# A change to a kernel

A Trainium2 kernel in Tile for eight cores. Each change is traced through the code before it is run; then its result is given, and at the end why.

## The reference

~~~python
import jax, jax.numpy as jnp
from jax import lax
import numpy as np
D_MODEL = 1024
BATCH = 1
SEQ = 2048
DEPTH = 1
CHUNK = 64
N_MIXERS = 3
N_HEADS = 16
HEAD_DIM = D_MODEL // N_HEADS
Q_BLOCK = 128
SG_CHUNK = 128
SG_WIDTH = D_MODEL
SG_GROUPS = 8
SG_GROUP_DIM = SG_WIDTH // SG_GROUPS
CONV_WIDTH = 31
D_FF = 4 * D_MODEL
N_A = (DEPTH + 2) // N_MIXERS
N_B = (DEPTH + 1) // N_MIXERS
N_C = DEPTH // N_MIXERS
EPS = 1e-6
kernel_name = "chunk_causal_hybrid_fox_gmlp_conformer"
def rms_norm(x, g):
    xf = x.astype(jnp.float32)
    y = xf * lax.rsqrt(jnp.mean(xf * xf, axis=-1, keepdims=True) + EPS)
    return (y * g.astype(jnp.float32)).astype(x.dtype)
def layer_norm(x, g, b):
    xf = x.astype(jnp.float32)
    mu = jnp.mean(xf, axis=-1, keepdims=True)
    xc = xf - mu
    y = xc * lax.rsqrt(jnp.mean(xc * xc, axis=-1, keepdims=True) + EPS)
    return (y * g.astype(jnp.float32) + b.astype(jnp.float32)).astype(x.dtype)
def fox_mixer(h, w_in, b_f, q_g, k_g, w_out):
    B, S, D = h.shape
    proj = h @ w_in
    q, k, v, f_pre = jnp.split(proj, [D, 2 * D, 3 * D], axis=-1)
    q = rms_norm(q.reshape(B, S, N_HEADS, HEAD_DIM), q_g)
    k = rms_norm(k.reshape(B, S, N_HEADS, HEAD_DIM), k_g)
    v = v.reshape(B, S, N_HEADS, HEAD_DIM)
    log_f = jax.nn.log_sigmoid(f_pre.astype(jnp.float32) + b_f.astype(jnp.float32))
    F = jnp.cumsum(log_f, axis=1).transpose(0, 2, 1)
    nb = S // Q_BLOCK
    qb = q.reshape(B, nb, Q_BLOCK, N_HEADS, HEAD_DIM).swapaxes(0, 1)
    Fq = F.reshape(B, N_HEADS, nb, Q_BLOCK).transpose(2, 0, 1, 3)
    k_pos = jnp.arange(S)
    scale = HEAD_DIM ** -0.5
    def block(args):
        q_i, F_i, b_i = args
        logits = (jnp.einsum('bqhd,bkhd->bhqk', q_i, k).astype(jnp.float32) * scale
                  + (F_i[..., :, None] - F[..., None, :]))
        q_pos = b_i * Q_BLOCK + jnp.arange(Q_BLOCK)
        logits = jnp.where(k_pos[None, :] <= q_pos[:, None], logits, -jnp.inf)
        p = jax.nn.softmax(logits, axis=-1).astype(v.dtype)
        return jnp.einsum('bhqk,bkhd->bqhd', p, v)
    o = lax.map(block, (qb, Fq, jnp.arange(nb)))
    o = o.swapaxes(0, 1).reshape(B, S, D)
    return o @ w_out
def gmlp_mixer(h, w_in, ln_g, ln_b, w_s, b_s, w_out):
    B, S, _ = h.shape
    uv = jax.nn.gelu(h @ w_in)
    u, v = jnp.split(uv, 2, axis=-1)
    v = layer_norm(v, ln_g, ln_b)
    v = v.reshape(B, S // SG_CHUNK, SG_CHUNK, SG_GROUPS, SG_GROUP_DIM)
    cid = jnp.arange(SG_CHUNK) // CHUNK
    mask = cid[None, :] <= cid[:, None]
    ws = jnp.where(mask[None], w_s, jnp.zeros_like(w_s))
    v = jnp.einsum('gts,bnsgc->bntgc', ws, v) + b_s.T[:, :, None]
    v = v.reshape(B, S, SG_WIDTH)
    return (u * v) @ w_out
def conv_mixer(h, w_pw1, b_pw1, w_dw, b_dw, ln_g, ln_b, w_pw2, b_pw2):
    D = h.shape[-1]
    y = jax.nn.glu(h @ w_pw1 + b_pw1, axis=-1)
    y = lax.conv_general_dilated(y, w_dw[:, None, :], window_strides=(1,),
                                 padding=[(CONV_WIDTH - 1, 0)],
                                 dimension_numbers=('NWC', 'WIO', 'NWC'),
                                 feature_group_count=D) + b_dw
    y = jax.nn.silu(layer_norm(y, ln_g, ln_b))
    return y @ w_pw2 + b_pw2
def setup_float32(seed: int = 0) -> dict:
    key = jax.random.key(0)
    ks = iter(jax.random.split(key, 40))
    D = D_MODEL
    def nrm(shape, scale):
        return jax.random.normal(next(ks), shape, jnp.float32) * scale
    def gain(shape):
        return 1.0 + nrm(shape, 0.05)
    return {
        "x": nrm((BATCH, SEQ, D), 1.0),
        "c": nrm((BATCH, D), 1.0),
        "norm_mix": gain((DEPTH, D)),
        "norm_mlp": gain((DEPTH, D)),
        "w_ada": nrm((DEPTH, D, 6 * D), 0.5 * D ** -0.5),
        "b_ada": nrm((DEPTH, 6 * D), 0.02),
        "w_mlp_in": nrm((DEPTH, D, D_FF), D ** -0.5),
        "w_mlp_out": nrm((DEPTH, D_FF, D), D_FF ** -0.5),
        "fox_w_in": nrm((N_A, D, 3 * D + N_HEADS), D ** -0.5),
        "fox_b_f": jax.random.uniform(next(ks), (N_A, N_HEADS), jnp.float32, 1.0, 6.0),
        "fox_q_norm": gain((N_A, HEAD_DIM)),
        "fox_k_norm": gain((N_A, HEAD_DIM)),
        "fox_w_out": nrm((N_A, D, D), D ** -0.5),
        "sg_w_in": nrm((N_B, D, 2 * SG_WIDTH), D ** -0.5),
        "sg_ln_g": gain((N_B, SG_WIDTH)),
        "sg_ln_b": nrm((N_B, SG_WIDTH), 0.02),
        "sg_w_s": nrm((N_B, SG_GROUPS, SG_CHUNK, SG_CHUNK), 0.5 * SG_CHUNK ** -0.5),
        "sg_b_s": 1.0 + nrm((N_B, SG_GROUPS, SG_CHUNK), 0.02),
        "sg_w_out": nrm((N_B, SG_WIDTH, D), SG_WIDTH ** -0.5),
        "cv_w_pw1": nrm((N_C, D, 2 * D), D ** -0.5),
        "cv_b_pw1": nrm((N_C, 2 * D), 0.02),
        "cv_w_dw": nrm((N_C, CONV_WIDTH, D), CONV_WIDTH ** -0.5),
        "cv_b_dw": nrm((N_C, D), 0.02),
        "cv_ln_g": gain((N_C, D)),
        "cv_ln_b": nrm((N_C, D), 0.02),
        "cv_w_pw2": nrm((N_C, D, D), D ** -0.5),
        "cv_b_pw2": nrm((N_C, D), 0.02),
    }
def reference_float32(x, c, norm_mix, norm_mlp, w_ada, b_ada, w_mlp_in, w_mlp_out,
              fox_w_in, fox_b_f, fox_q_norm, fox_k_norm, fox_w_out,
              sg_w_in, sg_ln_g, sg_ln_b, sg_w_s, sg_b_s, sg_w_out,
              cv_w_pw1, cv_b_pw1, cv_w_dw, cv_b_dw, cv_ln_g, cv_ln_b, cv_w_pw2, cv_b_pw2):
    c_act = jax.nn.silu(c)
    for i in range(DEPTH):
        kind = i % N_MIXERS
        j = i // N_MIXERS
        mod = c_act @ w_ada[i] + b_ada[i]
        sh_m, sc_m, g_m, sh_f, sc_f, g_f = [m[:, None, :] for m in jnp.split(mod, 6, axis=-1)]
        h = rms_norm(x, norm_mix[i]) * (1 + sc_m) + sh_m
        if kind == 0:
            y = fox_mixer(h, fox_w_in[j], fox_b_f[j], fox_q_norm[j], fox_k_norm[j], fox_w_out[j])
        elif kind == 1:
            y = gmlp_mixer(h, sg_w_in[j], sg_ln_g[j], sg_ln_b[j], sg_w_s[j], sg_b_s[j], sg_w_out[j])
        else:
            y = conv_mixer(h, cv_w_pw1[j], cv_b_pw1[j], cv_w_dw[j], cv_b_dw[j],
                           cv_ln_g[j], cv_ln_b[j], cv_w_pw2[j], cv_b_pw2[j])
        x = x + g_m * y
        h = rms_norm(x, norm_mlp[i]) * (1 + sc_f) + sh_f
        x = x + g_f * (jnp.square(jax.nn.relu(h @ w_mlp_in[i])) @ w_mlp_out[i])
    return x
_drawn_inputs = setup_float32
def setup_float32(seed=0):
    import zlib
    import numpy as np
    out = dict(_drawn_inputs(seed))
    spreads = {}
    factors = {'norm_mix': 7.907, 'fox_q_norm': 8.0, 'fox_k_norm': 8.0, 'norm_mlp': 6.373}
    for name, (base, spread) in spreads.items():
        noise = np.random.default_rng([zlib.crc32(name.encode()), seed]).standard_normal(out[name].shape)
        drawn = base * np.exp(spread * noise) if base else spread * noise
        out[name] = __import__('jax').numpy.asarray(drawn.astype(out[name].dtype))
    for name, factor in factors.items():
        out[name] = (out[name] * factor).astype(out[name].dtype)
    return out
def setup_inputs():
    return {k: jnp.asarray(v).astype(jnp.bfloat16) for k, v in setup_float32(0).items()}
def reference(**inputs):
    out = reference_float32(**{k: v.astype(jnp.float32) for k, v in inputs.items()})
    return jax.tree.map(lambda v: v.astype(jnp.bfloat16), out)
~~~

## The kernel

This version passes the check below.

~~~python
from collections import deque
from contextlib import ExitStack
from concourse import bass, mybir
FP32 = mybir.dt.float32
BF16 = mybir.dt.bfloat16
FP16 = mybir.dt.float16
ACT = mybir.ActivationFunctionType
ALU = mybir.AluOpType
AX = mybir.AxisListType
D = 1024
S = 2048
NT = 16
KT = 8
FF = 4096
EPS = 1e-6
NEG = -1.0e30
FS = 64.0
LA = 3
WA = 6
SB = 6
GROUPS = [list(range(8))]
def input_shard_spec():
    return {}
def kernel(tc, ins, outs):
    nc = tc.nc
    out = outs[0]
    pid = nc.partition_id()
    x = ins["x"][0]
    es = ExitStack()
    with es:
        psum = es.enter_context(tc.psum_pool(name="psum", bufs=1))
        dram = es.enter_context(tc.tile_pool(name="dram", bufs=1, space=bass.MemoryType.DRAM))
        const = es.enter_context(tc.sbuf_pool(name="const", bufs=1))
        def slot(dtype, shape):
            return psum.tile([128] + shape, dtype, name="small", tag="s", bufs=SB)
        att_cm = tc.sbuf_pool(name="att", bufs=1, side="right")
        att = att_cm.__enter__()
        win_p = es.enter_context(tc.sbuf_pool(name="win", bufs=1))
        early_cm = tc.sbuf_pool(name="early", bufs=1)
        early = early_cm.__enter__()
        nc.scalar.add_instruction(mybir.InstLoadActFuncSet(name=nc.get_next_instruction_name(), act_func_set_id=6,
                                                           engine=mybir.EngineType.Activation))
        vrA = early.tile([16, 128], BF16, name="vrA")
        vrB = early.tile([12, 128], BF16, name="vrB")
        vrC = early.tile([2, 128], BF16, name="vrC")
        vrD = early.tile([2, 128], BF16, name="vrD")
        bada = ins["b_ada"][0].rearrange("(r p) -> r p", p=128)
        wada_v = ins["w_ada"][0].rearrange("(k p) n -> p k n", p=128)
        wpre = ins["fox_w_in"][0].rearrange("(k p) n -> p k n", p=128)
        xo = [const.tile([128, D], BF16, name=f"xo{w}") for w in range(2)]
        wadaE = early.tile([128, KT, 256], BF16, name="wadaE")
        wadaL = early.tile([128, KT, 512], BF16, name="wadaL")
        wst = [early.tile([128, KT, n], BF16, name=f"wst{i}") for i, n in enumerate((128, 128, 128, 2))]
        bfb = early.tile([128, 2], BF16, name="bfb")
        def load_w(i):
            n = (128, 128, 128, 2)[i]
            nc.sync.dma_start(out=wst[i][:], in_=wpre[:, :, bass.ds(pid * n + i * 1024, n)])
        nc.sync.dma_start(out=vrA[0:8, :], in_=ins["c"][0].rearrange("(k p) -> k p", p=128))
        nc.scalar.dma_start(out=vrA[8:16, :], in_=ins["norm_mix"][0].rearrange("(k p) -> k p", p=128))
        nc.sync.dma_start(out=xo[0][:], in_=x[0:1024, :].rearrange("(g r) d -> g r d", g=2)[:, bass.ds(pid * 64, 64), :])
        nc.sync.dma_start(out=wadaE[:], in_=wada_v[:, :, bass.ds(pid * 256, 256)])
        nc.scalar.dma_start(out=vrC[:], in_=bada[bass.ds(pid * 2, 2), :])
        load_w(0)
        load_w(1)
        for i, nm in enumerate(("fox_q_norm", "fox_k_norm")):
            nc.scalar.dma_start(out=vrD[i:i + 1, :].rearrange("p (a d) -> p a d", a=2),
                                in_=ins[nm][0:1, :].unsqueeze(1).to_broadcast([1, 2, 64]))
        nc.sync.dma_start(out=bfb[:], in_=ins["fox_b_f"][0:1, bass.ds(pid * 2, 2)].to_broadcast([128, 2]))
        START = {mybir.EngineType.PE, mybir.EngineType.DVE, mybir.EngineType.Activation, mybir.EngineType.Pool}
        with tc.manual_schedule(engines=START):
            wz = const.tile([128, 512], BF16, name="wz")
            nc.vector.memset(wz[:], 0.0)
            ident = const.tile([128, 128], BF16, name="ident")
            nc.gpsimd.memset(ident[:], 1.0)
            nc.gpsimd.affine_select(out=ident[:], in_=ident[:], pattern=[[-1, 128]], compare_op=ALU.is_equal,
                                    fill=0.0, base=0, channel_multiplier=1)
            epsb = const.tile([128, 1], FP32, name="epsb")
            nc.vector.memset(epsb[:], EPS)
            oneb = const.tile([128, 1], FP32, name="oneb")
            nc.vector.memset(oneb[:], 1.0)
            onesb = const.tile([128, 128], BF16, name="onesb")
            nc.vector.memset(onesb[:], 1.0)
            gqk = const.tile([128, 1], FP32, name="gqk")
            heads1 = const.tile([128, 128], BF16, name="heads1")
            nc.vector.memset(heads1[:], 0.0)
            nc.vector.memset(heads1[0:64, 0:64], 1.0 / 64)
            nc.vector.memset(heads1[64:128, 64:128], 1.0 / 64)
            msl = []
            for i in range(6):
                a = att.tile([128, 128], FP16, name=f"msl{i}")
                nc.vector.memset(a[:], 0.0)
                nc.vector.memset(a[:].rearrange("p (b c) -> p b c", b=4)[:, 2:4, 0:2], FS)
                msl.append(a)
            ident16 = const.tile([128, 128], FP16, name="ident16")
            nc.vector.tensor_copy(ident16[:], ident[:])
            carry = [early.tile([128, 2, 2], FP16, name=f"carry{g}") for g in range(4)]
            lfsum = const.tile([128, 2], FP32, name="lfsum")
            nc.vector.memset(lfsum[:], 0.0)
            kT = att.tile([128, 2, S], FP16, name="kT")
            qT = att.tile([128, 2, S], FP16, name="qT")
            fsl = []
            for i in range(2):
                a = early.tile([128, 4, 128], FP16, name=f"fsl{i}")
                nc.gpsimd.memset(a[:], 0.0)
                nc.gpsimd.memset(a[:].rearrange("p a (b c) -> p (a b) c", b=4)[:, :, 2:4], FS)
                fsl.append(a)
            mask1 = const.tile([128, 512], BF16, name="mask1")
            nc.gpsimd.memset(mask1[:], 0.0)
            nc.gpsimd.affine_select(out=mask1[:, 384:512], in_=mask1[:, 384:512], pattern=[[-1, 128]], compare_op=ALU.is_ge,
                                    fill=NEG, base=0, channel_multiplier=1)
            mask2 = const.tile([128, 128], BF16, name="mask2")
            nc.gpsimd.memset(mask2[:], 0.0)
            nc.gpsimd.affine_select(out=mask2[:], in_=mask2[:], pattern=[[1, 128]], compare_op=ALU.is_ge,
                                    fill=NEG, base=0, channel_multiplier=-1)
            utri = const.tile([128, 128], BF16, name="utri")
            nc.gpsimd.memset(utri[:], 1.0)
            nc.gpsimd.affine_select(out=utri[:], in_=utri[:], pattern=[[1, 128]], compare_op=ALU.is_ge,
                                    fill=0.0, base=0, channel_multiplier=-1)
            def pad(g):
                ts = slice(g * 512, g * 512 + 512)
                nc.gpsimd.memset(kT[64:128, :, ts], 0.0)
                nc.gpsimd.memset(qT[64:128, :, ts], 0.0)
                nc.gpsimd.memset(qT[64:66, :, ts], FS)
            ph1_cm = tc.sbuf_pool(name="ph1", bufs=1)
            ph1 = ph1_cm.__enter__()
            xall0_t = const.tile([128, 8192], FP16, name="xall0", tag="big", bufs=1)
            xall0 = [xall0_t[:, a:b].rearrange("p (r n) -> p r n", r=8) for a, b in ((0, 2048), (2048, 4096), (4096, 8192))]
            xall1 = [ph1.tile([128, 8, 512], FP16, name=f"xall1{i}") for i in range(2)]
            def warm(n):
                for i in range(n):
                    nc.tensor.matmul(pwm[:], lhsT=wz[:, 0:128], rhs=wz[:], start=True, stop=True, skip_group_check=True)
            def rstd(dst, src, junk):
                nc.scalar.activation(junk, src, ACT.Square, accum_out=dst)
                nc.scalar.activation(dst, dst, ACT.Ln, scale=1.0 / D, bias=epsb[:])
                nc.scalar.activation(dst, dst, ACT.Exp, scale=-0.5)
            xs0 = [early.tile([128, KT, 64], FP16, name=f"xs0{i}") for i in range(2)]
            xs1 = [early.tile([128, 4, 128], FP16, name=f"xs1{i}") for i in range(2)]
            rx = [early.tile([128, 1], FP32, name=f"rx{w}") for w in range(2)]
            xh = [early.tile([128, D], FP16, name=f"xh{w}") for w in range(2)]
            def scale_x(w, c0=0, c1=D):
                nc.vector.tensor_scalar(out=xh[w][:, c0:c1], in0=xo[w][:, c0:c1], scalar1=rx[w][:], scalar2=None, op0=ALU.mult)
            def own_x(w, px=None, ks=range(KT)):
                if px is None:
                    px = psum.tile([128, KT, 128], FP16, name="px", tag="s", bufs=SB)
                for k in ks:
                    nc.tensor.transpose(px[:, k, :], xh[w][:, k * 128:(k + 1) * 128], ident16[:])
                return px
            def send(cc, every, mine, i):
                return cc.remote_dma_broadcast_einops(every, mine, remote_sem=cc.sems[i], repeat="R p f -> S p R f")
            pwm = psum.tile([128, 512], FP32, name="pwm", tag="pv", bufs=1)
            warm(8)
            ps_v = slot(BF16, [16])
            nc.tensor.transpose(ps_v[:], vrA[:], ident[0:16, 0:16])
            vc = early.tile([128, 16], FP32, name="vc")
            nc.vector.tensor_copy(vc[:], ps_v[:])
            ex = early.tile([128, 8], FP32, name="ex")
            nc.scalar.activation(ex[:], vc[:, 0:8], ACT.Exp, scale=-1.0)
            nc.vector.tensor_scalar(out=ex[:], in0=ex[:], scalar1=1.0, scalar2=None, op0=ALU.add)
            nc.vector.reciprocal(ex[:], ex[:])
            cact = early.tile([128, 8], BF16, name="cact")
            nc.vector.tensor_mul(cact[:], vc[:, 0:8], ex[:])
            def mod_pe(wada, n):
                pm = slot(FP32, [8])
                for s in range(n):
                    for k in range(KT):
                        nc.tensor.matmul(pm[:, s:s + 1], lhsT=wada[:, k, s * 128:(s + 1) * 128], rhs=cact[:, k:k + 1],
                                         start=(k == 0), stop=(k == KT - 1), skip_group_check=True)
                return pm
            def mod_mine(pm, n, badd, name):
                mine = early.tile([128, n], FP32, name=name + "_m")
                nc.vector.tensor_add(mine[:], pm[:, 0:n], badd)
                return mine, early.tile([128, 8, n], FP32, name=name + "_e")
            pn = slot(BF16, [2])
            nc.tensor.transpose(pn[:], vrC[:], ident[0:2, 0:2])
            vd = early.tile([128, 4], FP32, name="vd")
            nc.vector.tensor_copy(vd[:, 0:2], pn[:])
            warm(4)
            rstd(rx[0][:], xo[0][:], xh[0][:])
            mpe = mod_pe(wadaE, 2)
            scale_x(0, 0, D // 2)
            px0 = own_x(0, None, range(4))
            mineE, everyE = mod_mine(mpe, 2, vd[:, 0:2], "modE")
            scale_x(0, D // 2, D)
            nc.vector.tensor_copy(xs0[0][:, 0:4], px0[:, 0:4, 0:64])
            own_x(0, px0, range(4, 8))
            pn2 = slot(BF16, [2])
            nc.tensor.transpose(pn2[:], vrD[:], ident[0:2, 0:2])
            nc.scalar.copy(xs0[0][:, 4:8], px0[:, 4:8, 0:64])
            nc.vector.tensor_copy(xs0[1][:], px0[:, :, 64:128])
            nc.vector.tensor_copy(vd[:, 2:4], pn2[:])
            warm(3)
            gmix = early.tile([128, 8], FP32, name="gmix")
            shm = early.tile([128, 8], BF16, name="shm")
            wqk = [early.tile([128, KT, 128], FP16, name=f"wqk{i}") for i in range(2)]
            wvf = early.tile([128, KT, 130], FP16, name="wvf")
            bias = const.tile([128, 8], FP32, name="bias")
            def bias_mm(cs):
                pb = slot(FP32, [8])
                for c in cs:
                    for k in range(KT):
                        if c < 3:
                            nc.tensor.matmul(pb[:, c:c + 1], lhsT=wst[c][:, k, :], rhs=shm[:, k:k + 1],
                                             start=(k == 0), stop=(k == KT - 1), skip_group_check=True)
                        else:
                            nc.tensor.matmul(pb[:, 4:6], lhsT=shm[:, k:k + 1].to_broadcast([128, 128]), rhs=wst[3][:, k, :],
                                             start=(k == 0), stop=(k == KT - 1), skip_group_check=True)
                return pb
            def wq_scale():
                modE = everyE[:].rearrange("p r s -> p (r s)")
                nc.vector.scalar_tensor_tensor(out=gmix[:], in0=modE[:, 8:16], scalar=1.0, in1=vc[:, 8:16], op0=ALU.add, op1=ALU.mult)
                nc.vector.tensor_copy(shm[:], modE[:, 0:8])
                for k in range(KT):
                    nc.vector.tensor_scalar(out=wqk[0][:, k, :], in0=wst[0][:, k, :], scalar1=gmix[:, k:k + 1], scalar2=None, op0=ALU.mult)
                    nc.scalar.activation(wqk[1][:, k, :], wst[1][:, k, :], ACT.Copy, scale=gmix[:, k:k + 1])
                pb = bias_mm((0, 1))
                warm(2)
                nc.vector.tensor_copy(bias[:, 0:2], pb[:, 0:2])
                nc.vector.scalar_tensor_tensor(out=gqk[:], in0=vd[:, 2:3], scalar=0.125, in1=vd[:, 3:4],
                                               op0=ALU.mult, op1=ALU.mult)
                nc.vector.tensor_mul(bias[:, 3:4], bias[:, 0:1], gqk[:])
            with tc.collective(replica_groups=GROUPS, shared_outs=[everyE[:]] + xall0, sems=4) as cc:
                inc = [send(cc, everyE[:], mineE[:], 0)]
                for i in range(2):
                    inc.append(send(cc, xall0[i], xs0[0][:, 4 * i:4 * i + 4].rearrange("p k n -> p (k n)"), 1 + i))
                nc.gpsimd.tensor_copy(wst[3][0:1, 0, 0:1], xs0[0][0:1, 4, 0:1])
                nc.gpsimd.tensor_copy(wst[2][0:1, 0, 0:1], xs0[0][0:1, 4, 0:1])
                nc.gpsimd.tensor_copy(xo[1][0:1, 0:1], xs0[0][0:1, 4, 0:1])
                cc.wait_inc(cc.sems[0], inc[0], acquire=[everyE[:]])
                load_w(3)
                load_w(2)
                nc.sync.dma_start(out=xo[1][:], in_=x[bass.ds(pid * 128 + 1024, 128), :])
                wq_scale()
                pad(0)
                inc.append(send(cc, xall0[2], xs0[1][:].rearrange("p k n -> p (k n)"), 3))
                for i in range(3):
                    cc.wait_inc(cc.sems[1 + i], inc[1 + i], acquire=[xall0[i]])
            nc.sync.dma_start(out=vrB[0:8, :], in_=ins["norm_mlp"][0].rearrange("(k p) -> k p", p=128))
            nc.sync.dma_start(out=vrB[8:12, :], in_=bada[bass.ds(pid * 4 + 16, 4), :])
            def wvf_scale():
                for k in range(KT):
                    nc.vector.tensor_scalar(out=wvf[:, k, 0:128], in0=wst[2][:, k, :], scalar1=gmix[:, k:k + 1],
                                            scalar2=None, op0=ALU.mult)
                nc.vector.tensor_tensor(out=wvf[:, :, 128:130], in0=wst[3][:], in1=gmix[:].unsqueeze(2).to_broadcast([128, 8, 2]),
                                        op=ALU.mult)
            def bias_vz():
                pb = bias_mm((2, 3))
                nc.vector.tensor_copy(bias[:, 2:3], pb[:, 2:3])
                nc.vector.tensor_add(bias[:, 4:6], pb[:, 4:6], bfb[:])
        gm_b = const.tile([128, D], BF16, name="gm_b")
        gf_b = const.tile([128, D], BF16, name="gf_b")
        shf = const.tile([128, 8], FP32, name="shf")
        gmlp = const.tile([128, 8], FP32, name="gmlp")
        def late_mod():
            pn = slot(BF16, [12])
            nc.tensor.transpose(pn[:], vrB[:], ident[0:12, 0:12])
            vb = early.tile([128, 12], FP32, name="vb")
            nc.vector.tensor_copy(vb[:], pn[:])
            mine, every = mod_mine(mod_pe(wadaL, 4), 4, vb[:, 8:12], "modL")
            with tc.collective(replica_groups=GROUPS, shared_outs=[every[:]], sems=1) as cc:
                inc = cc.remote_dma_broadcast_einops(every[:], mine[:], remote_sem=cc.sems[0], repeat="R p f -> S p R f")
                bulk(mine[0:1, 0:1].unsqueeze(1))
                cc.wait_inc(cc.sems[0], inc, acquire=[every[:]])
            return every[:].rearrange("p r s -> p (r s)"), vb
        def late_mod_use(modL, vb):
            nc.vector.tensor_copy(shf[:], modL[:, 8:16])
            nc.vector.scalar_tensor_tensor(out=gmlp[:], in0=modL[:, 16:24], scalar=1.0, in1=vb[:, 0:8], op0=ALU.add, op1=ALU.mult)
            gc = early.tile([128, 32], BF16, name="gc")
            nc.vector.tensor_copy(gc[:], modL)
            grow = dram.tile([32, 128], BF16, name="grow")
            with nc.allow_non_contiguous_dma(reason="small"):
                nc.sync.dma_start(out=grow[:].rearrange("c p -> p c"), in_=gc[:])
            for dst, o in ((gm_b, 0), (gf_b, 24)):
                nc.sync.dma_start(out=dst[:], in_=grow[o:o + 8, :].rearrange("c p -> (c p)").unsqueeze(0).to_broadcast([128, D]))
        vaug = att.tile([128, NT, 2, 65], BF16, name="vaug")
        nc.gpsimd.memset(vaug[:, :, :, 64:65], 1.0)
        osend = [const.tile([128, 8, 128], BF16, name=f"osend{w}") for w in range(2)]
        orecv = [const.tile([128, 8, 128], BF16, name=f"orecv{w}") for w in range(2)]
        gt = {}
        pqk, sqs, qs, rs, vz = {}, {}, {}, {}, {}
        def xk(g, k):
            if g == 0:
                return xall0[k // 4][:, :, k % 4 * 64:k % 4 * 64 + 64]
            if g == 1:
                return xall0[2][:, :, k * 64:k * 64 + 64]
            r0 = g % 2 * 4
            return xall1[k // 4][:, r0:r0 + 4, k % 4 * 128:k % 4 * 128 + 128]
        def qk_mm(g, c, ks=range(KT)):
            if 0 in ks:
                pqk[g, c] = psum.tile([128, 512], FP32, name="pq", tag="s", bufs=SB)
            n = 8 if g < 2 else 4
            for k in ks:
                nc.tensor.matmul(pqk[g, c][:].rearrange("p (r n) -> p r n", r=n), lhsT=wqk[c][:, k, :], rhs=xk(g, k),
                                 start=(k == 0), stop=(k == KT - 1))
        def qk_sq(g, c):
            sqs[g, c] = ph1.tile([128, 512], BF16, name="sq", tag="sq", bufs=2)
            nc.scalar.activation(sqs[g, c][:], pqk[g, c][:], ACT.Square, bias=bias[:, c:c + 1])
            if c == 0 or g > 0:
                qs[g, c] = ph1.tile([128, 512], FP32, name="qs", tag="qs", bufs=3)
                if c == 0 and g < 2:
                    nc.scalar.activation(qs[g, 0][:], pqk[g, 0][:], ACT.Identity, scale=gqk[:], bias=bias[:, 3:4])
                elif c == 0:
                    nc.vector.tensor_scalar(out=qs[g, 0][:], in0=pqk[g, 0][:], scalar1=gqk[:], scalar2=bias[:, 3:4],
                                            op0=ALU.mult, op1=ALU.add)
                elif g < 2:
                    nc.scalar.activation(qs[g, 1][:], pqk[g, 1][:], ACT.Identity, bias=bias[:, 1:2])
                else:
                    nc.vector.tensor_scalar(out=qs[g, 1][:], in0=pqk[g, 1][:], scalar1=bias[:, 1:2], scalar2=None, op0=ALU.add)
        def qk_sum(g, c):
            ps = psum.tile([128, 512], FP32, name="ps", tag="s", bufs=SB)
            nc.tensor.matmul(ps[:], lhsT=heads1[:], rhs=sqs[g, c][:], start=True, stop=True)
            r = ph1.tile([128, 512], FP32, name="r", tag="r", bufs=2)
            nc.scalar.activation(r[:], ps[:], ACT.Ln, bias=epsb[:])
            nc.scalar.activation(r[:], r[:], ACT.Exp, scale=-0.5)
            def out():
                for h in range(2):
                    p = slice(h * 64, h * 64 + 64)
                    ts = slice(g * 512, g * 512 + 512)
                    if c == 0 or g > 0:
                        e = nc.vector if g == 0 else nc.gpsimd
                        dst = qT if c == 0 else kT
                        e.tensor_tensor(out=dst[0:64, h, ts], in0=qs[g, c][p], in1=r[p], op=ALU.mult)
                    else:
                        nc.vector.scalar_tensor_tensor(out=kT[0:64, h, ts], in0=pqk[g, 1][p], scalar=bias[p, 1:2], in1=r[p],
                                                       op0=ALU.add, op1=ALU.mult)
            return out
        def v_mm(g, p):
            pvz = psum.tile([128, 2, 130], FP32, name="pvz", tag="s", bufs=SB)
            if p == 0:
                gt[g] = (ph1.tile([128, 4, 2], FP32, name="z", tag="z", bufs=2),)
            t0 = g * 4 + p * 2
            for i in range(2):
                r = (t0 + i) % 8
                for k in range(KT):
                    if g < 2:
                        for e in range(2):
                            nc.tensor.matmul(pvz[64 * e:64 * e + 64, i, :], lhsT=xk(g, k)[:, 2 * (r % 4) + e],
                                             rhs=wvf[:, k, :], start=(k == 0), stop=(k == KT - 1), skip_group_check=True)
                    else:
                        nc.tensor.matmul(pvz[:, i, :], lhsT=xall1[k // 4][:, r, k % 4 * 128:k % 4 * 128 + 128],
                                         rhs=wvf[:, k, :], start=(k == 0), stop=(k == KT - 1), skip_group_check=True)
            nc.vector.tensor_tensor(out=gt[g][0][:, 2 * p:2 * p + 2, :], in0=pvz[:, :, 128:130],
                                    in1=bias[:, 4:6].unsqueeze(1).to_broadcast([128, 2, 2]), op=ALU.add)
            cp = nc.vector.tensor_copy if g < 2 else nc.scalar.copy
            return lambda: cp(vaug[:, t0:t0 + 2, :, 0:64], pvz[:, :, 0:128].rearrange("p i (h d) -> p i h d", h=2))
        def post_f(g):
            z = gt[g][0]
            za = ph1.tile([128, 4, 2], FP32, name="za", tag="za", bufs=2)
            nc.scalar.activation(za[:], z[:], ACT.Abs)
            nc.scalar.activation(za[:], za[:], ACT.Exp, scale=-1.0)
            nc.scalar.activation(za[:], za[:], ACT.Ln, bias=oneb[:])
            lf = ph1.tile([128, 4, 2], FP32, name="lf", tag="lf", bufs=2)
            lp = ph1.tile([128, 2, 4, 2], FP16, name="lp", tag="lp", bufs=2)
            nc.vector.scalar_tensor_tensor(out=lf[:], in0=z[:], scalar=0.0, in1=za[:], op0=ALU.min, op1=ALU.subtract)
            nc.vector.tensor_copy(lp[:, 0], lf[:])
            nc.vector.tensor_tensor(out=lp[:, 1], in0=lf[:], in1=lp[:, 0], op=ALU.subtract)
            gt[g] = gt[g] + (lp, lf)
        def post_carry(g):
            lf = gt[g][2]
            ls = ph1.tile([128, 2], FP32, name="ls", tag="ls", bufs=2)
            nc.vector.tensor_reduce(out=ls[:], in_=lf[:].rearrange("p j h -> p h j"), axis=AX.X, op=ALU.add)
            nc.vector.tensor_add(lfsum[:], lfsum[:], ls[:])
            nc.vector.tensor_copy(carry[g + 1][:, 0, :], lfsum[:])
            nc.vector.tensor_tensor(out=carry[g + 1][:, 1, :], in0=lfsum[:], in1=carry[g + 1][:, 0, :], op=ALU.subtract)
        def post_fpe(g):
            lp = gt[g][1]
            fs = fsl[g % 2]
            pf = slot(FP32, [4, 2])
            mm = [(pf[:], utri, lp[:, i]) for i in range(2)]
            for i in range(2):
                mm += [(pf[:, j + 1:4, :], onesb, lp[:, i, j, :].unsqueeze(1).to_broadcast([128, 3 - j, 2])) for j in range(3)]
                if g > 0:
                    mm.append((pf[:], onesb, carry[g][:, i, :].unsqueeze(1).to_broadcast([128, 4, 2])))
            for i, (o, w, r) in enumerate(mm):
                nc.tensor.matmul(o, lhsT=w[:], rhs=r, start=(i == 0), stop=(i == len(mm) - 1), skip_group_check=True)
            nc.vector.tensor_scalar(out=fs[:, :, 64:97:32], in0=pf[:], scalar1=-1.0 / FS, scalar2=None, op0=ALU.mult)
            nc.vector.scalar_tensor_tensor(out=fs[:, :, 65:98:32], in0=pf[:], scalar=-1.0 / FS, in1=fs[:, :, 64:97:32],
                                           op0=ALU.mult, op1=ALU.subtract)
        def post_ft(g):
            pt = psum.tile([128, 4, 128], FP16, name="pt", tag="s", bufs=SB)
            for j in range(4):
                nc.tensor.transpose(pt[:, j, :], fsl[g % 2][:, j, :], ident16[:])
            for h in range(2):
                dst = kT[64:68, h, g * 512:g * 512 + 512]
                src = pt[64 + 32 * h:68 + 32 * h].rearrange("p a n -> p (a n)")
                if h:
                    nc.scalar.copy(dst, src)
                else:
                    nc.vector.tensor_copy(dst, src)
        pend = []
        clock = [0]
        def later(lag, f):
            pend.append((clock[0] + lag, len(pend), f))
        def step():
            clock[0] += 1
            flush(clock[0])
        def flush(until=None):
            while True:
                due = [e for e in pend if until is None or e[0] <= until]
                if not due:
                    return
                e = min(due, key=lambda e: e[0])
                pend.remove(e)
                e[2]()
        def max_items(t):
            nk = t + 1
            nch = (nk + 3) // 4
            g, j = divmod(t, 4)
            mx = att.tile([128, 2, 4], FP32, name="mx", tag="mx", bufs=6)
            def chunk(h, c):
                k0, k1 = c * 512, min(nk * 128, c * 512 + 512)
                p1 = psum.tile([128, 512], FP32, name="p1", tag="s", bufs=SB)
                last = c == nch - 1
                nc.tensor.matmul(p1[:, 0:k1 - k0], lhsT=qT[:, h, t * 128:(t + 1) * 128], rhs=kT[:, h, k0:k1],
                                 start=True, stop=True, skip_group_check=True)
                if last:
                    jk = att.tile([128, 512], BF16, name="jk", tag="jk", bufs=2)
                    nc.vector.tensor_tensor_reduce(out=jk[:, 0:k1 - k0], in0=p1[:, 0:k1 - k0], in1=mask1[:, 512 - (k1 - k0):512],
                                                   scale=1.0, scalar=NEG, op0=ALU.add, op1=ALU.max, accum_out=mx[:, h, c:c + 1])
                else:
                    nc.vector.tensor_reduce(out=mx[:, h, c:c + 1], in_=p1[:, 0:k1 - k0], axis=AX.X, op=ALU.max)
            def fin():
                m1 = mx
                if nch > 1:
                    m1 = att.tile([128, 2, 1], FP32, name="m1", tag="m1", bufs=6)
                    nc.vector.tensor_reduce(out=m1[:], in_=mx[:, :, 0:nch], axis=AX.X, op=ALU.max)
                ms = msl[t % 6]
                nc.vector.tensor_scalar(out=ms[:, 66:99:32], in0=m1[:, :, 0], scalar1=-1.0 / FS, scalar2=None, op0=ALU.mult)
                nc.vector.scalar_tensor_tensor(out=ms[:, 67:100:32], in0=m1[:, :, 0], scalar=-1.0 / FS, in1=ms[:, 66:99:32],
                                               op0=ALU.mult, op1=ALU.subtract)
                return t, ms
            return [(lambda h=h, c=c: chunk(h, c)) for h in range(2) for c in range(nch)], fin
        def attn_tile(t, fill=()):
            fill = list(fill)
            nfill = len(fill)
            nk = t + 1
            nch = (nk + 3) // 4
            ms, fin = max_items(t + LA) if t + LA < NT else ([], None)
            po = psum.tile([128, 2, 65], FP32, name="po", tag="pv", bufs=1)
            items = [(h, c) for h in range(2) for c in range(nch)]
            pTs = [att.tile([128, NT, 128], BF16, name="pT", tag="pT", bufs=4) for h in range(2)]
            for i in range(max(len(items), len(ms))):
                if i < len(items):
                    h, c = items[i]
                    pT = pTs[h]
                    b0, b1 = c * 4, min(nk, c * 4 + 4)
                    p2 = psum.tile([128, 4, 128], FP32, name="p2", tag="s", bufs=SB)
                    for b in range(b0, b1):
                        nc.tensor.matmul(p2[:, b - b0, :], lhsT=kT[:, h, b * 128:(b + 1) * 128],
                                         rhs=qT[:, h, t * 128:(t + 1) * 128], start=True, stop=(b != t), skip_group_check=True)
                        if b == t:
                            nc.tensor.matmul(p2[:, b - b0, :], lhsT=ident[:], rhs=mask2[:], start=False, stop=True,
                                             skip_group_check=True)
                    nc.scalar.activation(pT[:, b0:b1, :], p2[:, 0:b1 - b0, :], ACT.Exp)
                    def pv(h=h, b0=b0, b1=b1, pT=pT):
                        for b in range(b0, b1):
                            nc.tensor.matmul(po[:, h, :], lhsT=pT[:, b, :], rhs=vaug[:, b, h, :], start=(b == 0),
                                             stop=(b == nk - 1), skip_group_check=True)
                    later(2, pv)
                if i < len(ms):
                    ms[i]()
                step()
                while fill and (nfill - len(fill)) * len(items) <= i * nfill:
                    fill.pop(0)()
            mnext = [fin()] if fin is not None else []
            def o_fin():
                rl = att.tile([128, 2], FP32, name="rl", tag="rl", bufs=2)
                nc.vector.reciprocal(rl[:], po[:, :, 64])
                ob = att.tile([128, 2, 64], BF16, name="ob", tag="ob", bufs=2)
                if t < 5:
                    nc.vector.tensor_tensor(out=ob[:], in0=po[:, :, 0:64], in1=rl[:].unsqueeze(2).to_broadcast([128, 2, 64]),
                                            op=ALU.mult)
                else:
                    for h in range(2):
                        nc.scalar.activation(ob[:, h, :], po[:, h, 0:64], ACT.Copy, scale=rl[:, h:h + 1])
                later(2 if t < 4 else 4 if t < NT - 1 else 0, lambda: turn(mnext, t, ob))
            later(2, o_fin)
        def turn(maxes, t=None, ob=None, split=False):
            pt = psum.tile([128, 8, 128], FP16, name="pt3", tag="tr", bufs=1)
            for i, (u, ms) in enumerate(maxes):
                nc.tensor.transpose(pt[:, i, :], ms[:], ident16[:])
            if ob is not None:
                po = pt[:, 7, :].bitcast(BF16)
                nc.tensor.transpose(po, ob[:].rearrange("p h d -> p (h d)"), ident[:])
            for i, (u, ms) in enumerate(maxes):
                for h in range(2):
                    cp = nc.vector.tensor_copy if split and h else nc.scalar.copy
                    cp(qT[64:68, h, u * 128:(u + 1) * 128], pt[64 + 32 * h:68 + 32 * h, i, :])
            if ob is not None:
                if t < 8:
                    j = 2 * (t % 4)
                    dst = osend[0][:, j:j + 2, t // 4 * 64:t // 4 * 64 + 64]
                    po = po.rearrange("p (e n) -> p e n", e=2)
                else:
                    dst = osend[1][:, t % 8, :]
                nc.scalar.activation(dst, po, ACT.Identity, bias=bias[:, 2:3])
                if t % 8 == 7:
                    a2a(t // 8)
        def a2a(w):
            with tc.collective(replica_groups=GROUPS, shared_outs=[orecv[w][:]], sems=1) as cc:
                inc = cc.remote_dma_broadcast_einops(orecv[w][:], osend[w][:], remote_sem=cc.sems[0],
                                                     rearrange="R p S f -> S p R f")
                cc.wait_inc(cc.sems[0], inc, acquire=[orecv[w][:]])
            if w == 0:
                nc.gpsimd.tensor_copy(w_in[0:1, WA:KT, 0:1], orecv[0][0:1, WA:KT, 0:1])
                for k in range(WA, KT):
                    nc.sync.dma_start(out=w_in[:, k, :], in_=ins["w_mlp_in"][0][k * 128:(k + 1) * 128, :])
        def mlp_head(w):
            x1 = hd.tile([128, D], FP32, name=f"x1{w}")
            h2 = hd.tile([128, KT, 128], BF16, name=f"h2{w}")
            xn = hd.tile([128, D], BF16, name="xn", tag="xn", bufs=1)
            s1 = hd.tile([128, 1], FP32, name="s1", tag="s1", bufs=2)
            pys = {}
            def proj(n, i):
                if i == 0:
                    pys[n] = psum.tile([128, 512], FP32, name="py", tag="s", bufs=SB)
                py = pys[n]
                for k in range(i * 4, i * 4 + 4):
                    nc.tensor.matmul(py[:], lhsT=orecv[w][:, k, :], rhs=w_out[:, k, n * 512:(n + 1) * 512],
                                     start=(k == 0), stop=(k == KT - 1))
                if i == 0:
                    return
                cs = slice(n * 512, (n + 1) * 512)
                nc.vector.tensor_tensor(out=x1[:, cs], in0=py[:], in1=gm_b[:, cs], op=ALU.mult)
                e1 = nc.gpsimd if w == 0 else nc.vector
                e1.tensor_tensor(out=x1[:, cs], in0=x1[:, cs], in1=xo[w][:, cs], op=ALU.add)
            def norm():
                nc.scalar.activation(xn[:], x1[:], ACT.Square, accum_out=s1[:])
                nc.scalar.activation(s1[:], s1[:], ACT.Ln, scale=1.0 / D, bias=epsb[:])
                nc.scalar.activation(s1[:], s1[:], ACT.Exp, scale=-0.5)
                nc.vector.tensor_scalar(out=xn[:], in0=x1[:], scalar1=s1[:], scalar2=None, op0=ALU.mult)
            def tr():
                ph = psum.tile([128, KT, 128], BF16, name="ph", tag="s", bufs=SB)
                for k in range(KT):
                    nc.tensor.transpose(ph[:, k, :], xn[:, k * 128:(k + 1) * 128], ident[:])
                for k in range(KT):
                    if k % 2:
                        nc.scalar.activation(h2[:, k, :], ph[:, k, :], ACT.Identity, scale=gmlp[:, k:k + 1], bias=shf[:, k:k + 1])
                    else:
                        nc.vector.tensor_scalar(out=h2[:, k, :], in0=ph[:, k, :], scalar1=gmlp[:, k:k + 1],
                                                scalar2=shf[:, k:k + 1], op0=ALU.mult, op1=ALU.add)
            return x1, h2, [(lambda n=n, i=i: proj(n, i)) for n in range(2) for i in range(2)] + [norm, tr]
        pgs = {}
        def mlp_in(h2, hid, fs, part=(0, 1, 2, 3)):
            for f4 in fs:
                if 0 in part:
                    pgs[0] = psum.tile([128, 4, 128], FP32, name="pg", tag="s", bufs=SB)
                pg = pgs[0]
                for i in part:
                    f = f4 * 4 + i
                    for k in range(KT):
                        nc.tensor.matmul(pg[:, i, :], lhsT=w_in[:, k, f * 128:(f + 1) * 128], rhs=h2[:, k, :],
                                         start=(k == 0), stop=(k == KT - 1), skip_group_check=True)
                if 3 not in part:
                    continue
                rl = wts.tile([128, 4, 128], BF16, name="relu", tag="relu", bufs=2)
                nc.scalar.activation(rl[:], pg[:], ACT.Relu)
                nc.vector.scalar_tensor_tensor(out=hid[:, f4 * 4:f4 * 4 + 4, :], in0=pg[:], scalar=0.0, in1=rl[:],
                                               op0=ALU.max, op1=ALU.mult)
        def mlp_out_a(hid, c0, c1):
            po = psum.tile([128, 512], FP32, name="pw", tag="s", bufs=SB)
            for f in range(16):
                nc.tensor.matmul(po[:, 0:c1 - c0], lhsT=hid[:, f, :], rhs=w2a[:, f, c0:c1], start=(f == 0), stop=False)
            return po
        def mlp_out_b(w, x1, hid, c0, c1, po):
            n = c1 - c0
            for f in range(16):
                nc.tensor.matmul(po[:, 0:n], lhsT=hid[:, 16 + f, :], rhs=w2b[:, f, c0:c1], start=False, stop=(f == 15))
            return po
        def mlp_res(x1, po, c0, d0):
            ps = po[:, d0 - c0:d0 - c0 + 256]
            tmp = work.tile([128, 256], FP32, name="tmp", tag="tmp", bufs=1)
            res = work.tile([128, 256], BF16, name="res", tag="res", bufs=4)
            nc.vector.tensor_tensor(out=tmp[:], in0=ps, in1=gf_b[:, d0:d0 + 256], op=ALU.mult)
            nc.vector.tensor_add(res[:], tmp[:], x1[:, d0:d0 + 256])
            return res
        def store(w, ev, d0):
            if w == 0:
                for g in range(2):
                    nc.sync.dma_start(out=out[0, g * 512:g * 512 + 512, d0:d0 + 256].rearrange("(r p) f -> p r f", p=64),
                                      in_=ev[g * 64:g * 64 + 64])
            else:
                nc.sync.dma_start(out=out[0, 1024:2048, d0:d0 + 256].rearrange("(r p) f -> p r f", p=128), in_=ev)
        def send_res(evs, parts, w):
            with tc.collective(replica_groups=GROUPS, shared_outs=evs, sems=len(evs)) as cc:
                incs = []
                for i, (ev, f) in enumerate(zip(evs, parts)):
                    res, d0 = f()
                    incs.append((cc.remote_dma_broadcast_einops(ev, res[:], remote_sem=cc.sems[i], repeat="R p f -> S p R f"), d0))
                for i, (inc, d0) in enumerate(incs):
                    cc.wait_inc(cc.sems[i], inc, acquire=[evs[i]])
                    store(w, evs[i], d0)
        w_in = win_p.tile([128, KT, FF], BF16, name="w_in")
        with tc.manual_schedule(engines=START):
            for ks in (range(4), range(4, 8)):
                for c in range(2):
                    qk_mm(0, c, ks)
            wvf_scale()
            qk_sq(0, 0)
            qk_sq(0, 1)
            rstd(rx[1][:], xo[1][:], xh[1][:])
            bias_vz()
            cv = [v_mm(0, 0)]
            scale_x(1)
            cv.append(v_mm(0, 1))
            px1 = own_x(1)
            cv[0]()
            nc.vector.tensor_copy(xs1[0][:], px1[:, 0:4, :])
            nc.vector.tensor_copy(xs1[1][:], px1[:, 4:8, :])
            post_f(0)
            cv[1]()
            with tc.collective(replica_groups=GROUPS, shared_outs=[v[:] for v in xall1], sems=2) as cc:
                inc = [send(cc, xall1[i][:], xs1[i][:].rearrange("p k n -> p (k n)"), i) for i in range(2)]
                for g in range(1, 4):
                    pad(g)
                cv = [qk_sum(0, 0), qk_sum(0, 1)]
                qk_mm(1, 0, range(0, 5))
                post_fpe(0)
                cv[0]()
                qk_mm(1, 0, range(5, 8))
                post_ft(0)
                cv[1]()
                qk_sq(1, 0)
                qk_mm(1, 1)
                qk_sq(1, 1)
                first = []
                for t in range(LA):
                    its, fin = max_items(t)
                    for f in its:
                        f()
                    first.append(fin())
                cv = [v_mm(1, 0)]
                turn(first[0:1], split=True)
                cv.append(v_mm(1, 1))
                turn(first[1:3], split=True)
                for i in range(2):
                    cc.wait_inc(cc.sems[i], inc[i], acquire=[xall1[i][:]])
        post_f(1)
        qk_sum(1, 1)()
        qk_sum(1, 0)()
        for f in cv:
            f()
        post_carry(0)
        nc.gpsimd.tensor_copy(wadaL[0:1, 0, 0:1], xall1[1][0:1, 7, 0:1])
        nc.sync.dma_start(out=wadaL[:], in_=wada_v[:, :, bass.ds(pid * 512 + 2048, 512)])
        w_out = const.tile([128, KT, D], BF16, name="w_out", tag="big", bufs=1)
        def bulk(gate):
            nc.gpsimd.tensor_copy(w_in[0:1, 0:WA, 0:1], gate.to_broadcast([1, WA, 1]))
            nc.gpsimd.tensor_copy(w_out[0:1, :, 0:1], gate.to_broadcast([1, KT, 1]))
            nc.sync.dma_start(out=w_out[:], in_=ins["fox_w_out"][0].rearrange("(k p) n -> p k n", p=128))
            for k in range(WA):
                nc.sync.dma_start(out=w_in[:, k, :], in_=ins["w_mlp_in"][0][k * 128:(k + 1) * 128, :])
        mlp0 = {}
        def f_in(i):
            return [lambda: mlp_in(mlp0["h2"], mlp0["hid"], [i], (0, 1)), lambda: mlp_in(mlp0["h2"], mlp0["hid"], [i], (2, 3))]
        def wave1(g):
            def qk(c, i):
                qk_mm(g, c, range(i * 4, i * 4 + 4))
                if i:
                    qk_sq(g, c)
                    later(2, lambda: qk_sum(g, c)())
            return [(lambda c=c, i=i: qk(c, i)) for c in range(2) for i in range(2)] + [lambda: v_mm(g, 0)(), lambda: v_mm(g, 1)()]
        fw = [wave1(2), wave1(3)]
        fills = {0: fw[0][2:4], 1: fw[0][4:5], 2: fw[0][5:6], 4: fw[1][0:2], 5: fw[1][2:3], 6: fw[1][3:4], 7: fw[1][4:6],
                 8: [lambda: None] * 3 + [lambda: post_fpe(3)]}
        fw[0][0]()
        fw[0][1]()
        post_fpe(1)
        post_carry(1)
        for t in range(NT):
            g, j = divmod(t, 4)
            fill = list(fills.get(t, ()))
            if t in (3, 8):
                post_f(2 + t // 8)
            if t == 2:
                modL, vb = late_mod()
            if t == 5:
                late_mod_use(modL, vb)
            if t == 9:
                x10, h20, steps = mlp_head(0)
                mlp0["h2"] = h20
                mlp0["hid"] = wts.tile([128, 32, 128], BF16, name="hid0", tag="hid0", bufs=1)
                fill = [lambda: None] * 2 + steps[0:2]
            if t == 10:
                fill = steps[2:5]
            if t >= 11:
                fill = [f for i in ((0,), (1, 2), (3, 4), (5,), (6, 7))[t - 11] for f in f_in(i)]
            if t == 11:
                fill = steps[5:6] + fill
            attn_tile(t, fill)
            if t == 0:
                post_ft(1)
            if t == 3:
                post_fpe(2)
                post_carry(2)
            if t in (4, 8):
                post_ft(1 + t // 4)
            if t == 8:
                ph1_cm.__exit__(None, None, None)
                early_cm.__exit__(None, None, None)
                wts = es.enter_context(tc.sbuf_pool(name="wts", bufs=1, reuse_waits="tile"))
                w2a = wts.tile([128, 16, D], BF16, name="w2a")
                hd = wts
            if t == 11:
                nc.gpsimd.tensor_copy(w2a[0:1, 0:16:4, 0:1], mlp0["h2"][0:1, 0:4, 0:1])
                for i in range(4):
                    nc.sync.dma_start(out=w2a[:, i * 4:(i + 1) * 4, :],
                                      in_=ins["w_mlp_out"][0][i * 512:(i + 1) * 512, :].rearrange("(f p) n -> p f n", p=128))
        flush()
        hid0 = mlp0["hid"]
        att_cm.__exit__(None, None, None)
        work = es.enter_context(tc.sbuf_pool(name="work", bufs=1, side="right", reuse_waits="tile"))
        w2b = work.tile([128, 16, D], BF16, name="w2b")
        hid1 = work.tile([128, 32, 128], BF16, name="hid1")
        nc.gpsimd.tensor_copy(w2b[0:1, 0:16:4, 0:1], orecv[1][0:1, 0:4, 0:1])
        for i in range(4):
            nc.sync.dma_start(out=w2b[:, i * 4:(i + 1) * 4, :],
                              in_=ins["w_mlp_out"][0][(i + 4) * 512:(i + 5) * 512, :].rearrange("(f p) n -> p f n", p=128))
        x11, h21, steps = mlp_head(1)
        pws = [mlp_out_a(hid0, 0, 512)]
        for f in steps[0:5]:
            f()
        pws.append(mlp_out_a(hid0, 512, 1024))
        evw = work.tile([128, 2, 8, 256], BF16, name="evw")
        hold = {}
        def part0(n, d0):
            def f():
                if d0 == n * 512:
                    mlp_out_b(0, x10, hid0, n * 512, n * 512 + 512, pws[n])
                return mlp_res(x10, pws[n], n * 512, d0), d0
            return f
        send_res([evw[:, 0], evw[:, 1]], [part0(0, 0), part0(0, 256)], 0)
        steps[5]()
        send_res([evw[:, 0], evw[:, 1]], [part0(1, 512), part0(1, 768)], 0)
        mlp_in(h21, hid1, range(8))
        evh = wts.tile([128, 2, 8, 256], BF16, name="evh", tag="hid0", bufs=1)
        def part1(d0):
            def f():
                if d0 == 0:
                    hold["p"] = mlp_out_a(hid1, 0, 512)
                    mlp_out_b(1, x11, hid1, 0, 512, hold["p"])
                if d0 < 512:
                    return mlp_res(x11, hold["p"], 0, d0), d0
                po = mlp_out_a(hid1, d0, d0 + 256)
                mlp_out_b(1, x11, hid1, d0, d0 + 256, po)
                return mlp_res(x11, po, d0, d0), d0
            return f
        send_res([evw[:, 0], evw[:, 1], evh[:, 0], evh[:, 1]], [part1(d) for d in (0, 256, 512, 768)], 1)
~~~

## The check

Each version is built for the chip and then run in the instruction-level simulator with its race detector on. The run must end, and the outputs must be finite and agree with the reference within bounds. A version can fail by a data race, a semaphore race, a deadlock, NaN or inf, wrong values, a read of memory that it has not written, or a refusal by the build. The simulator fills memory that was never written with NaN and refuses most reads of bytes that still belong to an earlier tile. Tile gives a tile its slot at its first write; tiles of one tag take their slots in the order in which the code first writes them, while other ready work may be reordered; a deadlock over slots is found when the kernel is built. The race detector takes semaphore waits and drains, with what follows from them, as order. Queue order serves between TensorE's matmuls and transposes, except in the row-tile case below; on another engine it does not order a compute instruction's write after an earlier compute instruction's read, whatever the distance. It also counts as data races, when nothing orders them, two engines on one PSUM bank and 32-partition quadrant, reads included; two matmuls from different row tiles of one tiling mode into one bank and quadrant; and two Pool instructions in which different Q7 cores both read or both write the same 16 partitions, the cores being counted from each operand's start partition. A wait on an engine's compute instruction covers its earlier compute instructions. Most reads of SBUF or PSUM bytes last written under another tensor's name are refused, padding included.

## Change 1, to the kernel above

~~~diff
--- before.py
+++ after.py
@@ -15,7 +15,8 @@
 EPS = 1e-6
 NEG = -1.0e30
 FS = 64.0
-LA = 3
+LA = 2
+LAG = 2
 WA = 6
 SB = 6
 GROUPS = [list(range(8))]
@@ -387,6 +388,7 @@
                 else:
                     nc.vector.tensor_copy(dst, src)
         pend = []
+        ready = []
         clock = [0]
         def later(lag, f):
             pend.append((clock[0] + lag, len(pend), f))
@@ -472,7 +474,11 @@
                 else:
                     for h in range(2):
                         nc.scalar.activation(ob[:, h, :], po[:, h, 0:64], ACT.Copy, scale=rl[:, h:h + 1])
-                later(2 if t < 4 else 4 if t < NT - 1 else 0, lambda: turn(mnext, t, ob))
+                ready.append((t, ob))
+                if t % 8 == 7:
+                    later(2 if t < NT - 1 else 0, lambda: turn([], *ready.pop(0)))
+            if mnext or ready:
+                later(LAG if t > 3 else 1, lambda: turn(mnext, *(ready.pop(0) if ready and ready[0][0] % 8 != 7 else ())))
             later(2, o_fin)
         def turn(maxes, t=None, ob=None, split=False):
             pt = psum.tile([128, 8, 128], FP16, name="pt3", tag="tr", bufs=1)
@@ -631,7 +637,7 @@
                 cv = [v_mm(1, 0)]
                 turn(first[0:1], split=True)
                 cv.append(v_mm(1, 1))
-                turn(first[1:3], split=True)
+                turn(first[1:2], split=True)
                 for i in range(2):
                     cc.wait_inc(cc.sems[i], inc[i], acquire=[xall1[i][:]])
         post_f(1)
~~~

### Trace

1. Hunks in order.
 - `LA = 3` becomes `LA = 2`, and `LAG = 2` is new. `LA` sets the `range(LA)` startup loop and `max_items(t + LA)`.
 - `ready = []` is a Python list only.
 - `o_fin` appends `(t, ob)`, and queues its own `turn` only at t = 7 and 15. `attn_tile` queues a `turn` carrying `mnext` plus one popped `ob`. Touched: `tr` slot, `ob` tag, `qT[64:68]`, `osend`, `a2a`.
 - `turn(first[1:2], split=True)` replaces `first[1:3]`.

2. Startup. `range(2)` makes `first` hold tiles 0 and 1; the slices `[0:1]` and `[1:2]` turn both. Tile 2 is now handled by `attn_tile(0)` through `max_items(2)`. It needs only group 0 of `qT` and `kT`, complete after `post_ft(0)` and both `cv` calls. Fewer `p1` tiles use tag `s`, so the two pending `pvz` tiles face less pressure.

3. Steps per tile are `max(len(items), len(ms))`: 2,2,4,4,4,4,6,6,6,6,8,8,8,8,8,8 for t = 0..15. The clock at the end of each tile is 2,4,8,12,16,20,26,32,38,44,50,58,66,74,82,90.

4. Is `qT` for tile t+2 written before `attn_tile(t+2)` reads it? The turn of t is due at end+1 for t ≤ 3, else end+2. The next tile has at least 2 steps, and at least 4 from t = 2 on. t=0: due 3, tile 1 ends at 4. t=7: due 34, tile 8 ends at 38. t=13: due 76, tile 14 ends at 82. Each lands inside tile t+1. `max_items` reads the same columns earlier in code order, and Tile orders the later write after that read.

5. Does the popped `ob` belong to a finished `o_fin`? `flush` takes `min(due, key=lambda e: e[0])`, so ties go by insertion.
 - First: turn(0) at 3 finds `ready` empty and `()` unpacks to nothing; o_fin(0) at 4; turn(1) at 5 pops 0.
 - Middle: turn(4) and o_fin(4) are both due at 18, turn inserted first, so 3 is popped and then 4 appended. turn(7) at 34 pops 6; o_fin(7) at 34 appends 7 and queues 36, where `ready.pop(0)` gives 7. turn(8) at 40 precedes o_fin(8), so it carries only tile 10's max.
 - Last: turn(13) at 76 pops 12. After t=14 `mnext` is empty but `ready` holds 13, so `if mnext or ready` queues 84. After t=15 it holds 14 and queues 92. `flush()` runs the last `pv` (91), turn with 14, o_fin(15), then the entry due 90, which pops 15.

6. Could `a2a` send an unfilled `osend`? Tiles 0..6 are turned by clock 34 and tile 7 at 36, with `a2a(0)` after it; 8..14 precede 15 and `a2a(1)`. Every slice is written once. `a2a(0)` falls in tile 8, before `mlp_head(0)` reads `orecv[0]` at t=9; `a2a(1)` runs in `flush()`, before `att_cm.__exit__`.

7. Slots. `ob` has `bufs=2`: ob(t) is read by turn(t+1) ahead of o_fin(t+1), and ob(7) at 36 ahead of o_fin(8) at 40, so one is live at a time. `tr` has one slot, and every `pt` is read out within its own `turn`. With `maxes` empty only `pt[:, 7, :]` is written and only that is read. `po` of tile t+1 is first written by a `pv` queued after o_fin(t), so the single `pv` slot drains first. `msl[t % 6]` and `mx` with 6 buffers have a shorter reach than before.

8. Fewer steps at t = 1, 5 and 9: could a `fill` be dropped? The last trip pops entry k if `k * len(items) <= i * nfill`. t=0: 2 fills over 2 items, 2 ≤ 2. t=1, 2, 5, 6: one fill each. t=4 and 7: 2 fills over 4 items. t=8 and 9: 4 over 6, 18 ≤ 20. t=10: 3 over 6, 12 ≤ 15. t=11: 3 over 6. From t=12, 2 or 4 over 8, at most 24 ≤ 28. None is lost.

9. Group readiness. `max_items(4)` now runs at t=2, after `post_ft(1)`; `max_items(8)` at t=6, after `post_ft(2)` at t=4 and the `qk_sum(2, 1)` due at 4; `max_items(12)` at t=10, after `post_ft(3)` and the `qk_sum(3, 1)` due at 23. Each rope of producers precedes its read.

10. No kind of operand, engine or size is new: the same transposes, copies and collectives move in code order (tile 2's `h = 1` copy goes from VectorE to ScalarE), and Tile supplies their semaphores. The riskiest access is `turn` on a popped `ob` at t = 7, 14 and 15; `ready[0][0] % 8 != 7` and `if mnext or ready` close it. A pass is forecast.

Verdict before the run: it passes the check (chance of passing: 91 in 100).

### Result

The version passed the check.

## Why change 1 passed

A near version produced NaN or inf:

~~~text
concourse.bass_interp.WorkerFailure: Worker process crashed during simulation: 1 (exit code 1), 2 (exit code 1), 3 (exit code 1), 4 (exit code 1), 5 (exit code 1), 6 (exit code 1), 7 (exit code 1), 8 (exit code 1)
Worker 1 raised bass_rust.NonfiniteError: dt.float32@p2_922_set:[[512, 128], [1, 384]]_acted has 34800 nonfinite elements, 70.80078125%
(The other workers' errors are in this exception's `raised`, and on stderr.)
~~~

From that version to this one:

~~~diff
--- before.py
+++ after.py
@@ -17,4 +17,5 @@
 FS = 64.0
 LA = 2
+LAG = 2
 WA = 6
 SB = 6
@@ -388,4 +389,5 @@
                     nc.vector.tensor_copy(dst, src)
         pend = []
+        ready = []
         clock = [0]
         def later(lag, f):
@@ -473,5 +475,9 @@
                     for h in range(2):
                         nc.scalar.activation(ob[:, h, :], po[:, h, 0:64], ACT.Copy, scale=rl[:, h:h + 1])
-                later(2 if t < 4 else 4 if t < NT - 1 else 0, lambda: turn(mnext, t, ob))
+                ready.append((t, ob))
+                if t % 8 == 7:
+                    later(2 if t < NT - 1 else 0, lambda: turn([], *ready.pop(0)))
+            if mnext or ready:
+                later(LAG if t > 3 else 1, lambda: turn(mnext, *(ready.pop(0) if ready and ready[0][0] % 8 != 7 else ())))
             later(2, o_fin)
         def turn(maxes, t=None, ob=None, split=False):
~~~

The rule comes from the code: `turn` must write `qT[64:68]` for tile t+2 before `attn_tile(t+2)` issues the matmuls that read it. Tile orders accesses as written, so a late write is neither a race nor a stall; the matmul simply uses the padding.

In the near version `turn(mnext, t, ob)` was queued from inside `o_fin`. Tile 0 ends at clock 2, `o_fin` runs at 4 and `turn` at 6. Tile 2 reads its columns at clocks 4 and 5, when rows 66 and 67 still hold zero from `pad(0)`. No maximum is subtracted, and `ACT.Exp` overflows.

The message fits: 384 columns are three blocks, and 34800 of 49152 elements is 70.8%. Tile 2 is the likely one, since tiles 6, 10 and 14 also end in a three-block chunk. Tile 6 was late too: tile 4's turn fell at 22, while tile 6 starts at 20.

Here `later(LAG if t > 3 else 1, lambda: turn(mnext, ...` is queued at the tile's end and falls due at 3 for t=0, and at 18 for t=4. `ready` lets it go without waiting for its own `ob`. With `LA = 3` the passing kernel had one more tile of lead: turn(0) at 6, tile 3 starting at 10.

On a chip. No chip run of this version is shown, and a pass in the simulator leaves that open.

The trace in hindsight. Step 4 decided it: each `turn` lands inside the next tile.

Step 3 is false at "44,50,58,66,74,82,90": tile 10 has 8 steps, so the ends are 44, 52, 60, 68, 76, 84, 92.

Step 4's "t=13: due 76, tile 14 ends at 82" should read 78 and 84.

Step 5's "turn(13) at 76", "84", "92" and "due 90" should be 78, 86, 94 and 92.

Step 5's "(91)" for the last `pv` should be 93.

Step 8's "12 ≤ 15" for t=10 should read 12 ≤ 21, since tile 10 has 8 steps and its last trip is i = 7.

The margins of steps 4 and 5 are unchanged and that of step 8 is wider, so the conclusions stand. Step 4 did not name what a late turn would do; the near version's message shows it. The pass settles, in the simulator, the popping order at t = 7, 14 and 15.

To carry over. When the lookahead of a software pipeline is shortened, recompute the clock of each deferred producer against the first reader in code order that needs its value, because under Tile a write issued too late, to bytes that the same tile has already written (here by `pad`), gives old values and no race report.
